# A change to a kernel

A Trainium2 kernel in raw Bass. Each change is traced through the code before it is run; then its result is given, and at the end why.

## The inputs

From the reference program:

~~~python
D_MODEL = 1024
BATCH = 1
SEQ = 256
DEPTH = 2
HEAD_DIM = 64
NA_HEADS = 8
DIFF_HEADS = 4
GQA_Q_HEADS = 8
GQA_KV_HEADS = 2
BRANCH_WIDTH = 512
N_BRANCHES = 3
D_FF = 2816
GRID_W = 64
NA_WIN_ROWS = 8
NA_WIN_COLS = 16
WINDOW = 128
BLOCK = 128
T5_BUCKETS = 32
T5_MAX_DIST = 128
T5_HEADS = DIFF_HEADS + GQA_Q_HEADS
NEG_INF = -1e30
EPS = 1e-6
PROJ_SPLITS = (
    NA_HEADS * HEAD_DIM, NA_HEADS * HEAD_DIM, NA_HEADS * HEAD_DIM,
    DIFF_HEADS * 2 * HEAD_DIM, DIFF_HEADS * 2 * HEAD_DIM, DIFF_HEADS * 2 * HEAD_DIM,
    GQA_Q_HEADS * HEAD_DIM, GQA_KV_HEADS * HEAD_DIM, GQA_KV_HEADS * HEAD_DIM,
)
W_IN_COLS = sum(PROJ_SPLITS)
PROJ_OFFSETS = tuple(sum(PROJ_SPLITS[:i + 1]) for i in range(len(PROJ_SPLITS) - 1))
DEPTH_2 = 1
CTX_LEN = 256
ATTN_HEADS = 8
ATTN_KV_HEADS = 2
GQA_GROUP = ATTN_HEADS // ATTN_KV_HEADS
RET_HEADS = 4
RET_QK_DIM = 64
RET_V_DIM = 128
ATTN_WIDTH = ATTN_HEADS * HEAD_DIM
RET_WIDTH = RET_HEADS * RET_V_DIM
PROJ_DIM = sum(PROJ_SIZES)
def setup_inputs(seed=0):
    out = dict(first_inputs(seed))
    for name, value in second_inputs(seed + 1).items():
        if name != "x":
            out[name + "_2"] = value
    return out
def setup_inputs(seed=0):
    import zlib
    import numpy as np
    out = dict(_drawn_inputs(seed))
    spreads = {}
    factors = {'b_gate': 8.0,
     'na_rpb': 3.671,
     'diff_subln_g': 3.543,
     'gqa_sink': 8.0,
     'b_ada_2': 5.007,
     'norm1_g_2': 3.627,
     'attn_q_norm_2': 8.0,
     'attn_k_norm_2': 8.0,
     'ret_gn_g_2': 5.542,
     'ret_gn_b_2': 8.0,
     'norm2_g_2': 3.077,
     'moe_b_grp_2': 8.0,
     'moe_b_exp_2': 7.673}
    for name, (base, spread) in spreads.items():
        noise = np.random.default_rng([zlib.crc32(name.encode()), seed]).standard_normal(out[name].shape)
        drawn = base * np.exp(spread * noise) if base else spread * noise
        out[name] = jnp.asarray(drawn.astype(out[name].dtype))
    for name, factor in factors.items():
        out[name] = (out[name] * factor).astype(out[name].dtype)
    return out
~~~

## The kernel

This version passes the check below. Parts that the changes do not touch are left out, as marked.

~~~python
import math
from contextlib import ExitStack
import numpy as np
import concourse.bass as bass
from concourse import mybir
ALU = mybir.AluOpType
ACT = mybir.ActivationFunctionType
F32 = mybir.dt.float32
FR = mybir.dt.float32r
U32 = mybir.dt.uint32
I32 = mybir.dt.int32
AX = mybir.AxisListType
P = 128
T = 256
TT = T // P
D = 1024
KD = D // P
DEPTH = 2
# ... lines 19 to 29 left out
SLOTS = 64
# ... lines 31 to 37 left out
RAW = 6
PAIRS = 4
PIECE = 1024
# ... lines 41 to 43 left out
CONST = {}
# ... lines 45 to 53 left out
VEC = {}
# ... lines 55 to 60 left out
def constants():
    c = np.zeros((P, CONST_N + 3 * P), np.float32)
    def put(name, a):
        at, n = CONST[name]
# ... lines 65 to 122 left out
LATE_BLOCK, LATE_TURNS = 1, 2
STORE_AT, REPEAT_AT, T5_AT, NA_AT = 20, (36, 42), 50, 56
NA_SHIFTS = 64
# ... lines 126 to 133 stand in the diff
    return j if 0 <= j < 24 and s != NORM_SPREAD else None
def turned_head(s):
# ... lines 136 to 153 left out
def stream_plan():
    plan = []
    def add(kind, key, c):
        plan.extend([(kind, key, c, 0), (kind, key, c, 1)])
    def ffn(key):
        for b in range(FF_BLOCKS + 1):
            if b < FF_BLOCKS:
                add("ffn_gate", key, b)
                add("ffn_up", key, b)
            if b:
                add("ffn_down", key, b - 1)
    for l in range(DEPTH):
        ffn((l, 0))
        for c in range(15):
            add("w_in", l, c)
        for s in range(MIX_STEPS):
            if s < 24:
                plan.append(("w_gate", l, s // 2, s % 2))
            j = merged_tile(s)
            if j is not None and j % 2 == 0:
                plan.append(("w_branch", l, j // 2, 0))
        for c in range(4):
            add("w_o", l, c)
        ffn((l, 1))
    for c in sorted(CHUNK_FIRST, key=CHUNK_FIRST.get):
        add("w_in2", 0, c)
    plan.extend(("w_out2", 0, c, half) for half in range(2) for c in OUT_ORDER[half])
    for pair in range(BLOCKS // 2):
# ... lines 182 to 188 stand in the diff
    def __call__(self, sem, n=1):
        self.seen[id(sem)] = self.seen.get(id(sem), 0) + n
# ... lines 191 to 199 left out
def build(nc, I, out):
    ctx = ExitStack()
    with ctx:
# ... lines 203 to 206 left out
        ps = ctx.enter_context(nc.psum_tensor("ps", [P, 8, 512], F32))
        with nc.sbuf_tensor("ring_over", [P, RING_OVER, LONG], F32) as ring_over:
            pass
        W = sb("W", [P, RAW, PIECE])
        WH = sb("WH", [P, PAIRS, PIECE], FR)
        WL = sb("WL", [P, PAIRS, PIECE], FR)
# ... lines 213 to 218 left out
        ones = sb("ones", [P, P])
        vec = sb("vec", [P, 256])
        eps = sb("eps", [P, 1])
# ... lines 222 to 230 left out
        subg = sb("subg", [P, 2])
# ... lines 232 to 261 left out
        def zone(*wanted):
            with ExitStack() as place_of:
                return [place_of.enter_context(nc.sbuf_tensor(*w)) for w in wanted]
        V, QK, yT, gT, Z, T5, S, PT, hh = zone(
# ... lines 266 to 268 left out
        _, ada_a, ada_b = zone(("V_only", [P, TT * 1152], F32), ("ada_a", [P, 2, PIECE], F32),
                               ("ada_b", [P, 2, PIECE], F32))
        ada_w = (ada_a, ada_b)
        mix_h = zone(("mix_h", [P, KD, T], FR))[0]
        mix_l = zone(("up_to_mix_l", [P, TT * 1152 + 22 * T], F32), ("mix_l", [P, KD, T], FR))[1]
        hid_h, hid_l = zone(("hid_h", [P, 2, 2 * T], FR), ("hid_l", [P, 2, 2 * T], FR))
        hT = zone(("gap", [P, ZONE // 4], F32), ("hT", [P, KD, T], F32))[1]
        h2h, h2l, XT, turned_place, Sel, Sel_a, SelW, SelW_a, SelT, sgE, hidE, hidT, yS, \
            place, slot, blocks, scan, first, ring_zone = zone(
            ("h2h", [P, TT, D], FR), ("h2l", [P, TT, D], FR), ("XT", [P, KD, QUAD * SLOTS], F32),
            ("turned_place", [P, LONG], F32),
            ("Sel", [P, TT, 2 * P], FR), ("Sel_a", [P, TT, 2 * P], F32), ("SelW", [P, 2, TT, P], F32),
# ... lines 281 to 292 left out
        lamrow = flat(T5[:, :, :])[:, 512:1024]
        lamprod = flat(T5[:, :, :])[:, 1024:1280]
        t5row = flat(T5[:, :, :])[0:12, 0:512]
# ... lines 296 to 301 stand in the diff
        Dm = gT[:, :, :].rearrange("p (h k) t -> p h k t", h=4)
        VR = flat(T5[:, :, :])[:, 0:2048].rearrange("p (a n) -> p a n", a=4)
        VA = flat(V[:, :, :])[:, 0:512].rearrange("p (a n) -> p a n", a=4)
# ... lines 305 to 308 left out
        def by_part(a, j):
            at = (j % 2) * 64
            return a[:, j // 2, :].rearrange("p (k m) -> p k m", k=KD)[:, :, at:at + 64]
        def const(name, rows=P):
            at, n = CONST[name]
            return C[0:rows, at:at + n]
        def col(name, k=0):
            return vec[:, VEC[name][0] + k:VEC[name][0] + k + 1]
        def cols(name):
            at, n = VEC[name]
            return vec[:, at:at + n]
# ... lines 320 to 322 left out
        na_scr = nc.dram_tensor("na_scr", (DEPTH * NA_H * NA_ROWS, P), F32, kind="Internal").ap()
        t5_scr = nc.dram_tensor("t5_scr", (12, 512), F32, kind="Internal").ap()
        na_rep = nc.dram_tensor("na_rep", (DEPTH * NA_H, NA_SHIFTS, NA_ROW), F32, kind="Internal").ap()
# ... lines 326 to 342 left out
        high_ready = ev("high_ready")
        low_ready = ev("low_ready")
# ... lines 345 to 371 left out
        pv_free = ev("head_outputs_copied")
        merge_ready = ev("branch_product_ready")
# ... lines 374 to 376 left out
        dn_factor = ev("head_factors_ready")
        dn_spread = ev("head_factors_spread")
        gate_ready = ev("tanh_ready")
        yn_ready = ev("diff_norm_ready")
# ... lines 381 to 439 left out
        ada_summed = ev("ada_summed")
        plan = stream_plan()
# ... lines 442 to 447 stand in the diff
        def piece_place(i):
            if i < moe_at:
                return W[:, i % RAW, :], raw_loaded[i % RAW], 16 * (i // RAW + 1)
# ... lines 451 to 458 left out
        def may_split(n, used, free=0, ahead=PAIRS - 1):
            if n >= len(split_at):
                return False
            return n < used + free or (n < used + ahead and split_at[n] - RAW < split_at[max(used - 3, 0)])
        def split_place(n):
            return WH[:, n % PAIRS, :], WL[:, n % PAIRS, :], n - PAIRS
        block = ctx.enter_context(nc.Block())
        def piece_source(kind, key, c, half):
            if kind == "ffn_down":
                w = I["ffn_w_down"][key[0], key[1]]
                at = (2 * c + half) * P
                return w[at:at + P, :].rearrange("(k p) n -> p k n", p=P)
            if kind == "w_branch":
                return I["w_branch"][key, c // 4].rearrange("(k p) n -> p k n", p=P)[:, :, (c % 4) * 256:(c % 4 + 1) * 256]
            if kind in ("ffn_gate", "ffn_up"):
# ... lines 474 to 485 left out
        def _(sp):
# ... lines 487 to 506 left out
            def load_ada(u):
                if ada_earlier(u) is not None and ada_earlier(u) < SUMMED_FROM:
                    sp.wait_ge(ada_used, ada_earlier(u) + 1)
                if ada_earlier(u) is not None and ada_earlier(u) >= SUMMED_FROM:
                    sp.wait_ge(ada_summed, ada_earlier(u) - SUMMED_FROM + 1)
                for l in range(DEPTH):
# ... lines 513 to 518 stand in the diff
                                 w[:, 4 * half:4 * half + 4, u * 256:(u + 1) * 256])\
                        .then_inc(ada_loaded[ada_buffer(u)], 16)
            def first_experts(pieces):
                for n in pieces:
                    if n == RING_RAW:
                        sp.wait_ge(pair_used, len(split_at))
# ... lines 525 to 534 left out
                    if n < RING_RAW:
                        last = max(moe_at - RAW + (slot - moe_at) % RAW for slot in (2 * n, 2 * n + 1))
                        sp.wait_ge(plain_used, plain_no[last] + 1)
                    kind, e, c, half = plan[moe_at + n]
                    src = piece_source(kind, e, c, half)
                    tile, loaded, _ = piece_place(moe_at + n)
                    sp.dma_start(tile.rearrange("p (k n) -> p k n", k=src.shape[1]), src).then_inc(loaded, 16)
            def stream(first, last):
                expert = {}
                for i in range(first, last):
# ... lines 545 to 557 left out
                    if back >= 0:
                        if back in split_no:
                            sp.wait_ge(low_ready, split_no[back] + 1)
# ... lines 561 to 565 left out
                    tile, loaded, _ = piece_place(i)
                    sp.dma_start(tile.rearrange("p (k n) -> p k n", k=src.shape[1]), src).then_inc(loaded, 16)
                    if plan[i] == ("w_in2", 0, CHUNK[ORDER[0]], 0):
                        sp.dma_start(moe_const[:, :], I["consts"][:, CONST_MOE:]).then_inc(moe_load, 16)
                        sp.wait_ge(m_ready, KD * DEPTH)
# ... lines 571 to 577 left out
            def store_bias_rows():
                sp.wait_ge(pad_load, 16)
                sp.dma_start(na_scr, padt[0:DEPTH * NA_H * NA_ROWS, :]).then_inc(scr, 16)
# ... lines 581 to 628 left out
        def _(pe):
            due = Due()
            turns = Turns()
            st = {"taken": 0, "pairs": 0, "ada": 0, "plain": 0}
            def mm(o, lhsT, rhs, start, stop, then=None, **kw):
                ins = nc.tensor.matmul(o, lhsT, rhs, start=start, stop=stop, skip_group_check=True, **kw)
                if then is not None:
                    ins.then_inc(then, 1)
                elif st["pairs"]:
                    ins.then_inc(pair_used, st["pairs"])
                    st["pairs"] = 0
                elif st["ada"]:
                    ins.then_inc(ada_used, st["ada"])
                    st["ada"] = 0
                elif st["plain"]:
                    ins.then_inc(plain_used, st["plain"])
                    st["plain"] = 0
                return ins
# ... lines 647 to 649 left out
            def mm3(o, stat, mov, start, stop, then=None):
                mm(o, stat[0], mov[0], start, False)
                mm(o, stat[0], mov[1], False, False)
                mm(o, stat[1], mov[0], False, stop, then=then)
# ... lines 654 to 659 left out
            def take(kind):
# ... lines 661 to 663 left out
                if i in split_no:
                    n = split_no[i]
                    pe.wait_ge(low_ready, n + 1)
# ... lines 667 to 670 left out
            def done_pair(n=1):
                st["pairs"] += n
            def done_plain(n=1):
                st["plain"] += n
            def at(w, a, n=P):
                return w[0][:, a:a + n], w[1][:, a:a + n]
# ... lines 677 to 704 left out
            def squares_by_strip():
                for k in range(KD):
                    if k % 2 == 0:
                        pe.wait_ge(sq_ready, due(sq_ready))
                    at = k % 4 * 32
# ... lines 710 to 756 left out
            def ffn(l, i):
                for b in range(FF_BLOCKS + 1):
                    if b < FF_BLOCKS:
                        two_tiles("ffn_gate", begin(), h_wait=b == 0, then=work_ready)
# ... lines 761 to 763 left out
                        two_tiles("ffn_up", begin(), then=work_ready)
# ... lines 765 to 820 left out
            for l in range(DEPTH):
                ffn(l, 0)
                proj = {}
                for c in range(15):
                    bank = begin()
                    if c not in (4, 5, 10, 11, 14):
                        two_tiles("w_in", bank, h_wait=c == 0, then=work_ready)
# ... lines 828 to 848 left out
                chunk = {}
                def scores(s):
                    branch = s // 8
# ... lines 852 to 854 left out
                    for q in range(TT):
                        for e in range(2):
                            i = s % 8 + e
                            if branch == 0:
                                qt_, kt_ = i // 2, 4 + i // 2
                            elif branch == 1:
# ... lines 861 to 863 left out
                            mm(ps[:, QK_BANK + e, q * T:(q + 1) * T], QK[e * 64:e * 64 + 64, qt_, q * P:(q + 1) * P],
                               QK[e * 64:e * 64 + 64, kt_, :], True, True, then=qk_first if q else None)
                def head_values(u):
                    branch, i = u // 8, u % 8
                    if i <= 1:
                        dve_did(proj[{0: 5, 1: 11, 2: 14}[branch]])
                    pe.wait_ge(pt_ready, 20 * l + (u + 1 if branch == 0 else 8 + i // 2 + 1 if branch == 1 else u - 3))
                    pe.wait_ge(pv_free, 12 * l + u // 2)
                    if u + 2 == NORM_SUMS + 1:
                        pe.wait_ge(dn_root, l + 1)
                    for k in range(2):
                        if branch == 1:
                            mm(ps[:, PV_BANK, 0:T], V[:, k, 512 + (i // 2) * P:512 + (i // 2 + 1) * P],
                               PT[:, 1, k * T:(k + 1) * T], k == 0, k == 1, then=pv_ready if k else None)
                            continue
                        for e in range(2):
                            vc = (i - 1 + e) * 64 if branch == 0 else 1024 + (i // 4) * 64
                            mm(ps[e * 64:e * 64 + 64, PV_BANK, 0:T], V[:, k, vc:vc + 64], PT[:, e, k * T:(k + 1) * T],
                               k == 0, k == 1, then=pv_ready if k and e else None)
                for s in range(MIX_STEPS):
                    if s < 24:
                        if s % 2 == 0:
                            scores(s)
                        i = s % 8
                        m = l * 12 + s // 2
                        if i % 2 == 0 and s >= 4:
                            pe.wait_ge(gate_scaled, m - 1)
                        w = take("w_gate")
                        for f in range(2):
                            for j in range(4):
                                last = i % 2 == 1 and j == 3
                                mm3(ps[:, m % 2, f * T:(f + 1) * T], at(w, j * 256 + f * P),
                                    h_at(4 * (i % 2) + j), i % 2 + f + j == 0, last,
                                    then=gate_done if f and last else None)
                        done_pair()
                    j = merged_tile(s)
                    if j is not None:
                        branch, i = j // 8, j % 8
                        if i == 0:
                            if branch == 1:
                                pe.wait_ge(yn_ready, due(yn_ready, 4))
                            else:
                                pe.wait_ge(pv_free, 12 * l + 4 * (branch + 1))
                        if i % 2 == 0:
                            chunk["b"] = take("w_branch")
                        if j == 0:
                            pe.wait_ge(work_free, turns.n)
# ... lines 911 to 921 stand in the diff
                    if 0 <= u < 24:
                        pe.wait_ge(p_ready, due(p_ready))
                    if turned_head(s) is not None:
# ... lines 925 to 933 left out
                    if s == NORM_SUMS:
                        pe.wait_ge(sq_ready, due(sq_ready))
                        for h in range(4):
                            mm(ps[h * 32:h * 32 + 32, PV_BANK, 0:T], ones[:, 0:32], QK[:, h, :], True, True,
                               then=dn_sums if h == 3 else None)
                    if s == NORM_SPREAD:
                        pe.wait_ge(dn_factor, l + 1)
                        pe.wait_ge(pv_free, 12 * l + 9)
# ... lines 942 to 948 stand in the diff
                    for half in range(2):
                        w = take("w_o")
                        for f in range(2):
                            for j in range(4):
# ... lines 953 to 955 left out
                                mm3(ps[:, c, f * T:(f + 1) * T], at(w, j * 256 + f * P),
                                    (mix_h[:, k, :], mix_l[:, k, :]), half + f + j == 0, k == KD - 1,
                                    then=acc_ready if f and k == KD - 1 else None)
                        done_pair()
# ... lines 960 to 962 left out
            def product(ws, bank, g, half):
# ... lines 964 to 966 left out
                for j in range(4):
# ... lines 968 to 972 left out
                    for f in rows:
                        mm3(bank[:, f * T:(f + 1) * T], at(w, j * 256 + f * P), (src[0][:, k, :], src[1][:, k, :]),
# ... lines 975 to 1003 left out
            held = {}
# ... lines 1005 to 1031 left out
            for s in range(19):
                if s < 16:
# ... lines 1034 to 1038 left out
                    if s >= 2:
                        pe.wait_ge(exps, 24 * DEPTH + s - 1)
# ... lines 1041 to 1097 left out
            def logits_and_squares(b):
# ... lines 1099 to 1102 left out
                for k in (2 * b, 2 * b + 1):
                    at = k % 2 * 64
# ... lines 1105 to 1107 left out
                for k in (2 * b, 2 * b + 1):
                    at = k % 4 * 32
                    mm(squares[at:at + 32, 0:T], ones[:, 0:32], mT[:, k, :], k < 4, k >= 4,
                       then=sum_ready if k == KD - 1 else None)
            for half in range(2):
                if half == 0:
                    dve_did(pv_idx[15])
                    pe.wait_ge(exps, 24 * DEPTH + 16)
                for c in OUT_ORDER[half]:
# ... lines 1117 to 1122 left out
                    for f in range(2):
                        if half == 0 and c == OUT_ORDER[0][3] and f == 1:
                            group_factors(root)
                        for j in range(4):
                            k = 4 * half + j
                            if half and c == OUT_ORDER[1][0] and f == 0:
                                pe.wait_ge(m_ready, KD * DEPTH + j + 1)
# ... lines 1130 to 1198 left out
            def hidden_product(kind, pair, x_idx=None):
                bank = begin()
                for j in range(2):
                    w = [take(kind) for e in range(2)]
                    for i in range(4):
                        k = 4 * j + i
                        for e in range(2):
                            if x_idx is not None and k % 2 + e == 0:
                                dve_did(x_idx - 3 + k // 2)
                            at = (pair % 2 * 2 + e) * SLOTS
# ... lines 1209 to 1219 left out
            def down_product():
# ... lines 1221 to 1224 left out
                for j in range(2):
                    w = [take("moe_down") for e in range(2)]
                    for c in (2 * j, 2 * j + 1):
                        for half in range(2):
                            at = (c % 2) * D + half * 512
# ... lines 1230 to 1271 left out
        def _(act):
            due = Due()
            turns = Turns()
            st = {"split": 0, "used": 0}
# ... lines 1276 to 1278 left out
            def halves(free=0, ahead=PAIRS - 1):
                while may_split(st["split"], st["used"], free, ahead):
                    n = st["split"]
                    i = split_at[n]
                    act.wait_ge(raw_loaded[i % RAW], 16 * (i // RAW + 1))
                    high, _, before = split_place(n)
                    if before >= 0:
                        act.wait_ge(pair_used, before + 1)
                    nc.scalar.activation(high, W[:, i % RAW, :], ACT.Copy).then_inc(high_ready, 1)
                    st["split"] += 1
            def used(n, ahead=PAIRS - 1):
                st["used"] += n
                halves(ahead=ahead)
# ... lines 1292 to 1314 left out
            def split_to(n):
                while st["split"] < n:
                    i = split_at[st["split"]]
                    act.wait_ge(raw_loaded[i % RAW], 16 * (i // RAW + 1))
                    high, _, before = split_place(st["split"])
                    act.wait_ge(pair_used, before + 1)
                    nc.scalar.activation(high, W[:, i % RAW, :], ACT.Copy).then_inc(high_ready, 1)
# ... lines 1322 to 1357 left out
            def set_up():
# ... lines 1359 to 1362 left out
                nc.scalar.activation(lf[:, :], dect[:, :], ACT.Ln, bias=1.0).then_inc(act_setup, 1)
# ... lines 1364 to 1395 left out
            def rows(tile, at, n, src):
                act.dma_start(vrow[at:at + n, tile, :], src).then_inc(loads, 16)
# ... lines 1398 to 1412 left out
            for l in range(DEPTH):
# ... lines 1414 to 1416 left out
                for c in range(15):
                    used(2)
                    act.wait_ge(work_ready, turns.n + 1)
                    turns.step()
                    if c == 0:
                        strips_out()
# ... lines 1423 to 1431 stand in the diff
                            for q in range(TT):
                                nc.scalar.activation(es[:, b, q:q + 1], sink[:, l * 8 + h:l * 8 + h + 1], ACT.Exp,
                                                     bias=nm[:, b, q:q + 1])
                        for q in range(TT):
                            ins = nc.scalar.activation(S[:, b, q * T:(q + 1) * T], S[:, b, q * T:(q + 1) * T], ACT.Exp,
                                                       bias=nm[:, b, q:q + 1], accum_out=sm[:, b, q:q + 1])
                        ins.then_inc(exps, 1)
                        if s % 2 == 1:
                            act.wait_ge(gate_scaled, due(gate_scaled))
                            for f in range(2):
                                t = s - 1 + f
                                g = gT[:, (t // 8 % 2) * 8 + t % 8, :]
                                ins = nc.scalar.activation(g, g, ACT.Tanh, bias=bgh[:, l * 24 + t:l * 24 + t + 1],
                                                           scale=0.5)
                            ins.then_inc(gate_ready, 1)
                    if s == NORM_SUMS:
                        act.wait_ge(pv_free, 12 * l + 8)
                        nc.scalar.activation(QK[:, 0:4, :], yT[:, 4:8, :], ACT.Square).then_inc(sq_ready, 1)
                    if turned_head(s) is not None:
                        act.wait_ge(turned, due(turned))
                        nc.scalar.activation(PT[:, turned_head(s) % 2, :], ps[:, TURN_BANK, :], ACT.Copy)\
# ... lines 1453 to 1467 stand in the diff
            split_to(in2_at + 4)
            def evac_wait(n):
# ... lines 1470 to 1475 left out
            def side(kind, piece):
                if kind == "ss":
                    n = 512 if piece in (0, 1) else 256
                    bank = look()
                    nc.scalar.activation(PT[:, piece % 2, 0:n], bank[:, 0:n], ACT.Sqrt, bias=eps[:, :],
                                                 scale=1.0 / HD).then_inc(rms, 1)
                turns.step()
            def decay(h):
# ... lines 1484 to 1486 left out
                nc.scalar.activation(ctxd, dist, ACT.Exp, bias=lf256[:, h:h + 1], scale=lf[:, h:h + 1])
                nc.scalar.activation(tmpD.rearrange("p (a t) -> p a t", a=2), dist, ACT.Exp,
                                     bias=lf256[:, 4 + h:5 + h], scale=dect[:, 4 + h:5 + h])
# ... lines 1490 to 1529 left out
            nc.scalar.activation(S[:, 0, 0:T], bank[:, 0:T], ACT.Sqrt, bias=eps[:, :], scale=1.0 / P).then_inc(rms, 1)
# ... lines 1531 to 1583 left out
            nc.scalar.activation(rstd_of[:, :], rstd_of[:, :], ACT.Sqrt, bias=eps[:, :], scale=1.0 / D)\
# ... lines 1585 to 1591 left out
        def _(dve):
            due = Due()
            turns = Turns()
            st = {"split": 0, "used": 0}
# ... lines 1596 to 1604 left out
            def link(ins):
                ins.then_inc(order, 1)
                dve.wait_ge(order, due(order))
            def rests(free=0, ahead=PAIRS - 1):
# ... lines 1609 to 1614 stand in the diff
                    st["split"] += 1
            def used(n, ahead=PAIRS - 1):
                st["used"] += n
                rests(ahead=ahead)
            def low(k, gain):
                dve.wait_ge(norm_h, due(norm_h))
                v.scalar_tensor_tensor(out=hl[:, k, :], in0=xT[:, k, :], scalar=gain(k), in1=hh[:, k, :].bitcast(F32),
                                       op0=ALU.mult, op1=ALU.subtract).then_inc(h_ready, 1)
# ... lines 1623 to 1627 left out
            def update_and_split(scale, gain):
                update(0, scale)
                update(1, scale)
                low(0, gain)
                low(1, gain)
                update(2, scale)
                low(2, gain)
                low(3, gain)
                update(3, scale)
                for k in range(4, KD):
                    low(k, gain)
# ... lines 1639 to 1651 left out
            def norm_factor():
                dve.wait_ge(rms, due(rms))
                v.reciprocal(rstd[:, :], rs[:, :]).then_inc(rstd_ready, 1)
# ... lines 1655 to 1659 left out
            def split_to(n):
                while st["split"] < n:
                    i = split_at[st["split"]]
                    dve.wait_ge(high_ready, st["split"] + 1)
                    high, low, _ = split_place(st["split"])
                    v.tensor_tensor(low, W[:, i % RAW, :], high.bitcast(F32), ALU.subtract).then_inc(low_ready, 1)
# ... lines 1666 to 1679 left out
            def modulate_context():
                gains()
                for b in range(5):
# ... lines 1683 to 1689 left out
                    if b:
                        dve.wait_ge(ctx_high, b)
                        v.tensor_tensor(hc_l[:, 2 * b - 2:2 * b, :], cT[:, 2 * b - 2:2 * b, :],
                                        hc_h[:, 2 * b - 2:2 * b, :].bitcast(F32), ALU.subtract).then_inc(ctx_low, 1)
# ... lines 1694 to 1696 left out
                v.tensor_copy(rt[:, 1, 0:1], eps[:, :]).then_inc(lrow_ready, 1)
# ... lines 1698 to 1756 left out
            def ada_columns(u):
# ... lines 1758 to 1761 left out
                bias = cols("b_ada")[:, 2 * u:2 * u + 2].rearrange("p (a n) -> p a n", n=1).to_broadcast([P, 2, 2])
                give(v.tensor_tensor(MOD[:, 2 * u:2 * u + 2, :], bank[:, 0:4].rearrange("p (a n) -> p a n", n=2),
                                     bias, ALU.add))
            def late_vectors():
# ... lines 1766 to 1777 left out
                v.tensor_copy(rt[:, 1, 0:1], eps[:, :]).then_inc(t5r, 1)
# ... lines 1779 to 1804 left out
            def ffn(l, i):
                for b in range(FF_BLOCKS):
# ... lines 1807 to 1822 left out
                    v.tensor_tensor(hid_l[:, b % 2, :], hid_f[:, b % 2, :], hid_h[:, b % 2, :].bitcast(F32),
                                    ALU.subtract).then_inc(hid_ready, 1)
# ... lines 1825 to 1847 left out
            v.memset(ones[:, :], 1.0).then_inc(setup, 1)
            link(v.memset(padt, 0.0))
            v.memset(eps_sq[:, :], EPS * EPS)
            v.memset(eps[:, :], EPS).then_inc(pad_ready, 1)
# ... lines 1852 to 1857 left out
            for b in range(4):
# ... lines 1859 to 1861 left out
                v.tensor_copy(rt[:, 0, b:b + 1], eps[:, :]).then_inc(x_tiles, 1)
# ... lines 1863 to 1866 left out
            for l in range(DEPTH):
# ... lines 1868 to 1871 left out
                for c in range(15):
# ... lines 1873 to 1883 left out
                    if c in (4, 5, 10, 11):
                        at = (c - 4) * 256 if c < 6 else 512 + (c - 10) * 256
# ... lines 1886 to 1889 left out
                    elif c == 14:
                        v.tensor_tensor(QK[:, 20, :], bank[:, 0:T], rstd[:, :], ALU.mult)
                        v.tensor_tensor(QK[0:64, 21, :], bank[64:128, 0:T], rstd[0:64, :], ALU.mult)
                        v.tensor_tensor(QK[64:128, 21, :], bank[0:64, 0:T], rstd[64:128, :], ALU.mult)
# ... lines 1894 to 1897 left out
                    else:
                        tile = {0: 0, 1: 2, 2: 4, 3: 6, 6: 8, 7: 10, 8: 12, 9: 14, 12: 16, 13: 18}[c]
                        scale = HD ** -0.5 if c in (0, 1, 6, 7, 12, 13) else 1.0
                        give(v.scalar_tensor_tensor(out=QK[:, tile:tile + 2, :], in0=by_two(bank), scalar=scale,
                                                    in1=factor_by_two(), op0=ALU.mult, op1=ALU.mult))
                for s in range(MIX_STEPS):
                    if s < 24:
                        branch, i, b = s // 8, s % 8, s % 4
                        dve.wait_ge(qk_first, due(qk_first))
                        bank = ps[:, QK_BANK + s % 2, :]
                        table_b = Z[:, i, :] if branch == 0 else T5[:, i // 2 if branch == 1 else 4 + i, :]
# ... lines 1909 to 1912 left out
                        link(v.tensor_reduce(mx[:, b, :], S[:, b, :].rearrange("p (a n) -> p a n", a=2), AX.X, ALU.max))
                        if branch == 2:
                            v.tensor_scalar(nm[:, b, :], mx[:, b, :], sink[:, l * 8 + i:l * 8 + i + 1], -1.0,
# ... lines 1916 to 1923 stand in the diff
                        bank = ps[:, MERGE_BANK + j % 2, :]
                        g = gT[:, (branch % 2) * 8 + i, :]
                        if branch == 0:
                            v.tensor_tensor(mT[:, i, :], bank[:, 0:T], g, ALU.mult).then_inc(merge_free, 1)
                            dve.wait_ge(merge_free, due(merge_free))
                        else:
# ... lines 1930 to 1932 left out
                            if branch == 2:
# ... lines 1934 to 1936 left out
                                    mixed_low(i - 1)
                            else:
                                link(ins)
# ... lines 1940 to 1955 stand in the diff
                            dve.wait_ge(gate_done, due(gate_done))
                            v.tensor_tensor(gT[:, (branch % 2) * 8 + i - 1:(branch % 2) * 8 + i + 1, :],
# ... lines 1958 to 1960 left out
                        if branch == 2:
                            link(v.tensor_tensor(sm[:, b, :], sm[:, b, :], es[:, b, :], ALU.add))
                        link(v.reciprocal(rc[:, b, :], sm[:, b, :]))
                        if branch == 1 and i % 2 == 1:
                            link(v.tensor_scalar(rc[:, b, :], rc[:, b, :], neglam[:, l:l + 1], None, ALU.mult))
                        for q in range(TT):
                            part = S[:, b, q * T:(q + 1) * T]
                            if branch == 1 and i % 2 == 1:
# ... lines 1969 to 1974 left out
                        if branch == 1 and i % 2 == 0:
                            dve.wait_ge(p_ready, l * 24 + s + 1)
                        if s % 2 == 1:
# ... lines 1978 to 1987 stand in the diff
                    update_and_split(0.5, lambda k: col("norm_g", (l + 1) * 24 + k))
                else:
# ... lines 1990 to 1993 left out
            def both(dst, swapped, src):
                v.tensor_copy(QK[0:64, swapped, :], src[64:128])
                return v.tensor_copy(QK[64:128, swapped, :], src[0:64])
            def side(kind, piece):
                n = 512 if piece in (0, 1, 4, 5) else 256
                r = raw[:, piece, 0:n]
                if kind == "ss":
# ... lines 2001 to 2003 left out
                    give(v.reciprocal(rr, rr))
                    given()
                    gain = qg[:, :] if piece < 2 else col("k_gain")
                    dst = QK[:, 4, :] if piece == 3 else r
                    ins = v.scalar_tensor_tensor(out=dst, in0=r, scalar=gain, in1=rr, op0=ALU.mult, op1=ALU.mult)
                    if piece == 3:
                        link(ins)
                        both(4, 6, QK[:, 4, :])
# ... lines 2012 to 2036 left out
            for p, g in enumerate(ORDER):
# ... lines 2038 to 2048 left out
                elif g <= 10:
                    a = 2 if g in (7, 9) else 0
                    at = 0 if g in (7, 8) else 256
# ... lines 2052 to 2068 left out
            for s in range(19):
                if s < 16:
# ... lines 2071 to 2078 left out
                    v.tensor_copy(rt[:, 2, 0:1], eps[:, :]).then_inc(ret_a, 1)
                    if -1 <= s - RESIDUAL_AT - 1 < KD:
                        normed_residual(s - RESIDUAL_AT - 1)
                if 0 <= s - 1 < 16:
                    b = (s - 1) % 4
                    dve.wait_ge(exps, due(exps))
                    v.reciprocal(rc[:, b, 0:1], sm[:, b, 0:1]).then_inc(rc_ready, 1)
# ... lines 2086 to 2111 left out
            for h in range(4):
                v.scalar_tensor_tensor(out=yT[:, 4 + h, :], in0=mT[:, h, :], scalar=col("gn_b", h),
                                       in1=QK[:, 14 + h, :], op0=ALU.add, op1=ALU.mult).then_inc(m_ready, 1)
# ... lines 2115 to 2129 left out
            v.reciprocal(rtok[:, :], rstd_of[:, :]).then_inc(rtok_ready, 1)
# ... lines 2131 to 2180 left out
            v.tensor_tensor(args[:, :, 4:5], best[:, 1, :, 1:2], best[:, 1, :, 0:1], ALU.subtract).then_inc(route_a, 1)
# ... lines 2182 to 2213 left out
            def block_table():
# ... lines 2215 to 2253 left out
                v.tensor_copy(rt[:, 3, 0:1], eps[:, :]).then_inc(table_ready, 1)
# ... lines 2255 to 2378 left out
            v.reciprocal(lamt[:, 0:TT], rstd_of[:, :]).then_inc(last_norm, 1)
            dve.wait_ge(last_norm, 1)
            for q in range(2):
                v.scalar_tensor_tensor(out=otok[:, 0, q * 512:(q + 1) * 512], in0=ps[:, q, :],
                                       scalar=lamt[:, 0:1], in1=final_rows[:, q * 512:(q + 1) * 512],
# ... lines 2384 to 2390 stand in the diff
          "ret_decay_fwd_2", "ret_decay_bwd_2", "ret_gn_g_2", "ret_gn_b_2", "w_out_2", "norm2_g_2", "moe_w_grp_2",
          "moe_b_grp_2", "moe_w_exp_2", "moe_b_exp_2", "moe_w_gate_2", "moe_w_up_2", "moe_w_down_2",
          "final_norm_g_2"]
# ... lines 2394 to 2407 left out
~~~

## The check

Each version is built for the chip and then run in the instruction-level simulator with its race detector on. The run must end, and the outputs must be finite and agree with the reference within bounds. A version can fail by a data race, a semaphore race, a deadlock, NaN or inf, wrong values, a read of memory that it has not written, or a refusal by the build. The simulator fills memory that was never written with NaN and refuses most reads of bytes that still belong to an earlier tile. The race detector takes semaphore waits and drains, with what follows from them, as order. Queue order serves between TensorE's matmuls and transposes, except in the row-tile case below; on another engine it does not order a compute instruction's write after an earlier compute instruction's read, whatever the distance. It also counts as data races, when nothing orders them, two engines on one PSUM bank and 32-partition quadrant, reads included; two matmuls from different row tiles of one tiling mode into one bank and quadrant; and two Pool instructions in which different Q7 cores both read or both write the same 16 partitions, the cores being counted from each operand's start partition. A wait on an engine's compute instruction covers its earlier compute instructions. Most reads of SBUF or PSUM bytes last written under another tensor's name are refused, padding included.

## Change 1, to the kernel above

~~~diff
--- before.py
+++ after.py
@@ -126,8 +126,6 @@
 MIX_STEPS = 37
 NORM_SUMS, NORM_SPREAD = 18, 20
 QK_BANK, TURN_BANK, PV_BANK, MERGE_BANK = 2, 4, 5, 6
-MIX_HALVES = (28, 31)
-MIX_RESTS = (29, 32)
 SPREAD_BANKS = (PV_BANK, MERGE_BANK, MERGE_BANK + 1, 1)
 def merged_tile(s):
     j = s - 12 if s < NORM_SPREAD else s - 13
@@ -182,7 +180,7 @@
         for kind in ("moe_gate", "moe_up", "moe_down"):
             plan.extend((kind, 2 * pair + e, j, 0) for j in range(2) for e in range(2))
     return plan
-SPLIT = ("ffn_gate", "ffn_up", "ffn_down", "w_in", "w_gate", "w_in2", "w_o")
+SPLIT = ("ffn_gate", "ffn_up", "ffn_down", "w_in", "w_gate", "w_branch", "w_in2", "w_o")
 class Due:
     def __init__(self):
         self.seen = {}
@@ -296,6 +294,9 @@
         bucket = flat(T5[:, :, :])[0:32, 1280:1792]
         ada_row = PT[:, 1, :].rearrange("p (a n) -> p a n", a=2)
         cT = gT[:, 8:16, :]
+        _, QK_r, yT_r = zone(("before_QK", [P, TT * 1152], F32), ("QK_r", [P, 22, T], FR), ("yT_r", [P, 12, T], FR))
+        y_high = (*(yT_r[:, k, :] for k in range(4)), *(QK_r[:, 12 + k, :] for k in range(4)), *(yT_r[:, 8 + k, :] for k in range(4)))
+        y_low = (*(QK_r[:, 4 + k, :] for k in range(4)), *(yT_r[:, 4 + k, :] for k in range(4)), *(QK_r[:, 16 + k, :] for k in range(4)))
         nT = flat(T5[:, :, :])[:, 0:2048].rearrange("p (k t) -> p k t", k=KD)
         hc_l = zone(("up_to_yT", [P, TT * 1152 + 22 * T], F32), ("hc_l", [P, KD, T], FR))[1]
         hc_h = zone(("up_to_VR", [P, TT * 1152 + 50 * T + NA_H * 6 * 64 + 2048], F32), ("hc_h", [P, KD, T], FR))[1]
@@ -442,6 +443,10 @@
         split_at = [i for i, piece in enumerate(plan) if piece[0] in SPLIT]
         split_no = {i: n for n, i in enumerate(split_at)}
         plain_no = {i: n for n, i in enumerate(i for i in range(len(plan)) if i not in split_no)}
+        pool_first = [split_no[plan.index(("w_gate", l, 0, 0))] for l in range(DEPTH)]
+        pool_last = [split_no[plan.index(("w_branch", l, 11, 0))] for l in range(DEPTH)]
+        def split_by_pool(n):
+            return any(pool_first[l] <= n <= pool_last[l] for l in range(DEPTH))
         in2_at = split_no[plan.index(("w_in2", 0, CHUNK[ORDER[0]], 0))]
         moe_at = plan.index(("moe_gate", 0, 0, 0))
         rest_at = plan.index(("moe_gate", COMMON, 0, 0))
@@ -513,6 +518,7 @@
                     if u == first_ada(l, 1):
                         sp.wait_ge(qk_free, 24 * (l + 1))
                         sp.wait_ge(yn_ready, 4 * (l + 1))
+                        sp.wait_ge(merge_ready, 24 * l + 16)
                 w = I["w_ada_2"][0].rearrange("(k p) n -> p k n", p=P)
                 for half in range(2):
                     sp.dma_start(ada_w[ada_buffer(u)][:, half, :].rearrange("p (k n) -> p k n", k=4),
@@ -911,11 +917,11 @@
                         if j >= 2:
                             pe.wait_ge(merge_free, 24 * l + j - 1)
                         for k in range(4):
-                            mm(ps[:, MERGE_BANK + j % 2, 0:T],
-                               chunk["b"][:, k * 256 + (i % 2) * P:k * 256 + (i % 2 + 1) * P],
-                               yT[:, branch * 4 + k, :], k == 0, k == 3, then=merge_ready if k == 3 else None)
+                            mm3(ps[:, MERGE_BANK + j % 2, 0:T], at(chunk["b"], k * 256 + (i % 2) * P),
+                                (y_high[branch * 4 + k], y_low[branch * 4 + k]), k == 0, k == 3,
+                                then=merge_ready if k == 3 else None)
                         if i % 2 == 1:
-                            done_plain()
+                            done_pair()
                     if value_heads(s) is not None:
                         head_values(value_heads(s))
                     u = s - 1
@@ -942,7 +948,7 @@
                         pe.wait_ge(merge_free, 24 * l + 8)
                         pe.wait_ge(gate_scaled, 12 * l + 10)
                         for h in range(4):
-                            mm(ps[:, SPREAD_BANKS[h], 0:T], ones[h * 32:h * 32 + 1, :], QK[h * 32:h * 32 + 1, 5, :],
+                            mm(ps[:, SPREAD_BANKS[h], 0:T], ones[h * 32:h * 32 + 1, :], QK[h * 32:h * 32 + 1, 8, :],
                                True, True, then=dn_spread)
                 pe.wait_ge(pt_ready, due(pt_ready))
                 for c in range(4):
@@ -1423,9 +1429,10 @@
                     if c == 1:
                         root()
                 for s in range(MIX_STEPS):
+                    j = merged_tile(s)
+                    used((s < 24) + (j is not None and j % 2 == 0))
                     if s < 24:
                         b = s % 4
-                        used(1)
                         act.wait_ge(smax, due(smax))
                         if s >= 16:
                             h = s - 16
@@ -1453,15 +1460,12 @@
                             .then_inc(pt_ready, 1)
                     if s == NORM_SUMS:
                         act.wait_ge(dn_sums, due(dn_sums))
-                        nc.scalar.activation(QK[:, 5, :], ps[:, PV_BANK, 0:T], ACT.Sqrt, bias=eps[:, :],
+                        nc.scalar.activation(QK[:, 8, :], ps[:, PV_BANK, 0:T], ACT.Sqrt, bias=eps[:, :],
                                              scale=1.0 / P).then_inc(dn_root, 1)
-                    if s in MIX_HALVES:
-                        used(1, ahead=0)
-                    j = merged_tile(s)
                     if j is not None and j >= 16:
                         act.wait_ge(m_ready, due(m_ready))
                         nc.scalar.activation(mix_h[:, j - 16, :], mT[:, j - 16, :], ACT.Copy).then_inc(mix_high, 1)
-                used(2, ahead=0)
+                used(4, ahead=0)
                 round_and_square(lambda k: col("norm_g", l * 24 + 16 + k), mixed=True)
                 ffn(l, 1)
             block_squares()
@@ -1609,6 +1613,11 @@
                 while may_split(st["split"], st["used"], free, ahead):
                     n = st["split"]
                     i = split_at[n]
+                    if split_by_pool(n):
+                        st["split"] += 1
+                        continue
+                    if n and split_by_pool(n - 1):
+                        dve.wait_ge(low_ready, n)
                     dve.wait_ge(high_ready, n + 1)
                     high, low, _ = split_place(n)
                     v.tensor_tensor(low, W[:, i % RAW, :], high.bitcast(F32), ALU.subtract).then_inc(low_ready, 1)
@@ -1916,8 +1925,8 @@
                                                      ALU.max, ALU.mult).then_inc(smax, 1)
                         else:
                             v.tensor_scalar(nm[:, b, :], mx[:, b, :], -1.0, None, ALU.mult).then_inc(smax, 1)
-                        used(1)
                     j = merged_tile(s)
+                    used((s < 24) + (j is not None and j % 2 == 0))
                     if j is not None:
                         branch, i = j // 8, j % 8
                         dve.wait_ge(merge_ready, due(merge_ready))
@@ -1940,16 +1949,28 @@
                     u = value_heads(s)
                     if u is not None:
                         dve.wait_ge(pv_ready, due(pv_ready))
-                        v.tensor_copy(yT[:, u // 2, :], ps[:, PV_BANK, 0:T]).then_inc(pv_free, 1)
+                        if u // 8 == 1:
+                            v.tensor_copy(yT[:, u // 2, :], ps[:, PV_BANK, 0:T]).then_inc(pv_free, 1)
+                        else:
+                            link(v.tensor_copy(y_high[u // 2], ps[:, PV_BANK, 0:T]))
+                            v.tensor_tensor(y_low[u // 2], ps[:, PV_BANK, 0:T], yT[:, u // 2, :], ALU.subtract)\
+                                .then_inc(pv_free, 1)
                     if s == NORM_SUMS + 1:
                         dve.wait_ge(dn_root, due(dn_root))
-                        v.reciprocal(QK[:, 5, :], QK[:, 5, :]).then_inc(dn_factor, 1)
+                        v.reciprocal(QK[:, 8, :], QK[:, 8, :]).then_inc(dn_factor, 1)
                     if s == NORM_SPREAD:
                         for h in range(4):
                             dve.wait_ge(dn_spread, due(dn_spread))
-                            v.scalar_tensor_tensor(out=yT[:, 4 + h, :], in0=yT[:, 4 + h, :], scalar=subg[:, l:l + 1],
-                                                   in1=ps[:, SPREAD_BANKS[h], 0:T],
-                                                   op0=ALU.mult, op1=ALU.mult).then_inc(yn_ready, 1)
+                            ins = v.scalar_tensor_tensor(out=yT[:, 4 + h, :], in0=yT[:, 4 + h, :],
+                                                         scalar=subg[:, l:l + 1], in1=ps[:, SPREAD_BANKS[h], 0:T],
+                                                         op0=ALU.mult, op1=ALU.mult)
+                        link(ins)
+                        for h in range(4):
+                            ins = v.tensor_copy(y_high[4 + h], yT[:, 4 + h, :])
+                        link(ins)
+                        for h in range(4):
+                            v.tensor_tensor(y_low[4 + h], yT[:, 4 + h, :], QK[:, 12 + h, :], ALU.subtract)\
+                                .then_inc(yn_ready, 1)
                     if s < 24:
                         branch, i, b = s // 8, s % 8, s % 4
                         if s % 2 == 1:
@@ -1978,10 +1999,8 @@
                             dve.wait_ge(gate_ready, due(gate_ready))
                             g = flat(gT[:, (branch % 2) * 8 + i - 1:(branch % 2) * 8 + i + 1, :])
                             link(v.tensor_scalar(g, g, 0.5, 0.5, ALU.mult, ALU.add))
-                    if s in MIX_RESTS:
-                        used(1, ahead=0)
                 mixed_low(KD - 1)
-                used(2, ahead=0)
+                used(4, ahead=0)
                 update_mixed(1.0, lambda k: col("norm_g", l * 24 + 16 + k))
                 ffn(l, 1)
                 if l + 1 < DEPTH:
@@ -2384,7 +2403,13 @@
                                        op0=ALU.mult, op1=ALU.mult).then_inc(otile, 1)
         @block.gpsimd
         def _(pool):
-            pass
+            for l in range(DEPTH):
+                pool.wait_ge(low_ready, pool_first[l])
+                for n in range(pool_first[l], pool_last[l] + 1):
+                    pool.wait_ge(high_ready, n + 1)
+                    high, low, _ = split_place(n)
+                    nc.gpsimd.tensor_tensor(low, W[:, split_at[n] % RAW, :], high.bitcast(F32), ALU.subtract)\
+                        .then_inc(low_ready, 1)
 _NAMES = ["x", "w_in", "w_branch", "w_gate", "b_gate", "w_o", "norm_g", "final_g", "ffn_w_gate", "ffn_w_up",
           "ffn_w_down", "na_rpb", "diff_lambda", "diff_subln_g", "gqa_sink", "rel_bias_table", "c_2", "ctx_2",
           "c_ctx_2", "w_ada_2", "b_ada_2", "norm1_g_2", "w_in_2", "attn_q_norm_2", "attn_k_norm_2",
~~~

### Trace

1. Hunks in order.
 - `MIX_HALVES` and `MIX_RESTS` are removed.
 - `w_branch` joins `SPLIT`.
 - New zone views `QK_r` [P,22,T] and `yT_r` [P,12,T], dtype FR, are placed with `y_high` and `y_low`.
 - `pool_first`, `pool_last` and `split_by_pool` are new.
 - SP gains `merge_ready >= 24*l + 16` before an ada load.
 - PE uses `mm3` for the branch product and `done_pair`; the spread operand moves from QK tile 5 to tile 8.
 - ACT and DVE change their `used` counts; the root goes to tile 8.
 - DVE skips the Pool's pieces, and writes `y_high` and `y_low` after head values and after the spread.
 - Pool gets a body that makes low halves and increments `low_ready`.

2. Piece numbering. Per layer the plan holds 24 `w_gate` and 12 `w_branch` pieces between `w_in` and `w_o`, so `pool_first..pool_last` is 36 contiguous split numbers. `done_plain()` goes from the branch product and `w_branch` leaves `plain_no`, so `plain_used` and `plain_no` shrink together. The source is 4 x 256 = 1024 columns, one piece.

3. Can DVE and Pool increments of `low_ready` mix? Pool starts with `pool.wait_ge(low_ready, pool_first[l])`, which is the count of all split pieces before it. DVE resumes behind `dve.wait_ge(low_ready, n)` with n = `pool_last + 1`, so Pool's 36 increments have arrived. The two phases are disjoint; no semaphore race.

4. Can Pool overwrite a WL slot that PE still reads? Piece n uses slot n % 4. ACT waits `pair_used >= n - 3` before it writes high n, and Pool waits `high_ready >= n + 1`, so PE's use of n-4 is covered. Every Pool operand starts at partition 0 and lies in SBUF, so each Q7 core keeps to its own 16 partitions. The Trainium skill bars GpSimd from PSUM, and none is touched here.

5. Does the earlier `used` make a cycle? At s = 12 ACT counts two pieces and may split up to index used+2, which needs `pair_used >= used - 1`, that is, `w_gate` of s = 12 done. Its increment rides on the first unsignalled matmul of j = 0. That matmul waits `pv_free >= 12*l + 4` and its own low half, which was counted already. At s = 21 the j = 8 product waits for four `yn_ready` from DVE step 20, none of which needs ACT step 21. At s = 31 (j = 18, chunk 9) DVE may reach the first `w_o` piece, index `pool_last+1`. Its high half needs chunk 8 done, which is signalled by the first matmul of j = 18; that needs merges through j = 16, done at DVE step 29. At the end, `used(4, ahead=0)` gives 36 + 4 against the former 24 + 1 + 1 + 2 without `w_branch`, so four `w_o` pieces are counted in both. Index `pool_last+4` waits for chunk 11, whose increment rides on the first `w_o` matmul. No cycle appears in the printed lines.

6. The ada buffers. Behind 2304 columns of V they cover QK tiles 0-7 and 8-15. New readers there are `y_low` of branch 0 (tiles 4-7) and `y_high` of branch 1 (tiles 12-15). `sp.wait_ge(merge_ready, 24 * l + 16)` follows the last of those products. `y_low` of branch 2 uses tiles 16-19, outside both buffers. Where that load stands in the SP stream is left out.

7. Tile 8 for the norm factor. Branch 1 queries (w_in chunk 6) fill tiles 8 and 9; the branch 1 scores at s = 8 are long past at s = 18. ACT's `dn_sums` wait follows those PE instructions. The reciprocal follows through `dn_root`, and the spread at s = 20 through `dn_factor`. Tile 8 is written as `QK` and read as `QK`, under one name.

8. The new y tiles at their writers. For head u = 1, u // 2 = 0 and u // 8 = 0, so the else arm runs:
 `link(v.tensor_copy(y_high[u // 2], ps[:, PV_BANK, 0:T]))`
 `y_high[0]` is `yT_r[:, 0, :]`. Next comes
 `v.tensor_tensor(y_low[u // 2], ps[:, PV_BANK, 0:T], yT[:, u // 2, :], ALU.subtract)`.
 There is one PSUM input and one SBUF input, which the skill's PSUM page allows. `link` makes DVE wait for the copy, so the order is sound.

9. Under which name are those bytes read? Is `yT_r` a view of `yT`? The line `_, QK_r, yT_r = zone(("before_QK", ...), ("QK_r", [P, 22, T], FR), ("yT_r", [P, 12, T], FR))` calls `nc.sbuf_tensor` anew, so `yT_r` is a separate tensor with its own name. Its offset is 2304 + 5632 columns, the same as the `up_to_yT` pad used for `hc_l`, so it lies exactly on `yT`. The copy therefore makes tile 0 bytes last written as `yT_r`, and the subtract reads them as `yT`. The check refuses most reads of bytes last written under another tensor's name.

10. Does any line make that read legal? Elsewhere the rounded half is read back on its own tensor: `hh[:, k, :].bitcast(F32)`, `high.bitcast(F32)`, `hid_h[:, b % 2, :].bitcast(F32)`. The new subtract uses no bitcast of `y_high`; it names `yT`. Nothing writes `yT` tile 0 between the two instructions. The refusal is met at the first head pair of layer 0, on any schedule.

11. The spread repeats it: `v.tensor_copy(y_high[4 + h], ...)` writes `QK_r` tile 12 + h, then `v.tensor_tensor(y_low[4 + h], yT[:, 4 + h, :], QK[:, 12 + h, :], ...)` reads `QK`. Its other input, `yT` tile 4 + h, was last written as `yT`, so that half is clean. The PE reads through `y_high` and `y_low` use the writers' names.

12. Weighing. Order, slot reuse and counting hold in the printed lines. The name mismatch of steps 9 and 11 is certain and comes early, before any branch product or output. The forecast is a refused read in layer 0, at DVE's first head-value subtract.

Verdict before the run: it reads memory that it has not written, or goes out of bounds (chance of passing: 4 in 100).

### Result

The version read memory that it had not written, or went out of bounds.

~~~text
RuntimeError: Attempt to read data for sbuf tensor yT (id: 60) accessed memory that's potentially conflicting with
  - yT_r (line 262, 
~~~

## Trying a fix

Steps 9 and 11 found it: `yT_r` against `yT` (id 60), message cut after line 262. Each subtract must read `y_high` bitcast. Separately, at s = 13 `done_pair()` counts `w_gate` before the older, still-read `w_branch`; that count must wait for the product.

~~~diff
--- before.py
+++ after.py
@@ -902,5 +902,6 @@
                                     h_at(4 * (i % 2) + j), i % 2 + f + j == 0, last,
                                     then=gate_done if f and last else None)
-                        done_pair()
+                        if merged_tile(s) is None or merged_tile(s) % 2 == 0:
+                            done_pair()
                     j = merged_tile(s)
                     if j is not None:
@@ -922,5 +923,5 @@
                                 then=merge_ready if k == 3 else None)
                         if i % 2 == 1:
-                            done_pair()
+                            done_pair(1 + (s < 24))
                     if value_heads(s) is not None:
                         head_values(value_heads(s))
@@ -1954,5 +1955,5 @@
                         else:
                             link(v.tensor_copy(y_high[u // 2], ps[:, PV_BANK, 0:T]))
-                            v.tensor_tensor(y_low[u // 2], ps[:, PV_BANK, 0:T], yT[:, u // 2, :], ALU.subtract)\
+                            v.tensor_tensor(y_low[u // 2], ps[:, PV_BANK, 0:T], y_high[u // 2].bitcast(F32), ALU.subtract)\
                                 .then_inc(pv_free, 1)
                     if s == NORM_SUMS + 1:
@@ -1970,5 +1971,5 @@
                         link(ins)
                         for h in range(4):
-                            v.tensor_tensor(y_low[4 + h], yT[:, 4 + h, :], QK[:, 12 + h, :], ALU.subtract)\
+                            v.tensor_tensor(y_low[4 + h], yT[:, 4 + h, :], y_high[4 + h].bitcast(F32), ALU.subtract)\
                                 .then_inc(yn_ready, 1)
                     if s < 24:
~~~

Both subtracts now read under the writer's name. An odd j with s < 24 releases the gate and branch pieces together, so `pair_used` follows plan order. At s = 13 the count rides on the head values, at s = 22 likely on the next gate matmul; both need only earlier ACT steps, so no cycle appears. The chief risk is the left-out place of the ada load, whose new `merge_ready` wait could stall SP before pieces still needed. Chance of passing: 66 in 100.

The patched version passed the check.

The run confirms the patch as a whole; the `done_pair` hunks had no run of their own, and nothing was run on a chip. By the code the release hunks remove the slot race; the two subtract hunks read the same bytes under the writer's name, so for that read a chip would do the same as before and only the check is satisfied. It gives up releasing that step's gate while an odd-j product runs, order the count needs. "At s = 13 the count rides on the head values" guesses at the unprinted `value_heads`, and the ada load's place is left out too.

## Why change 1 failed

The rule comes from the check's text: most reads of bytes last written under another tensor's name are refused. Before the change these lines had one name: the head values were written and read as `yT`, although `hc_l` and `mix_l` lay over the same bytes for other uses. `link` already orders copy and subtract, so this read would not harm a chip; only the checker objects.

The second rule is that a counter which frees ring slots must rise in the order of the pieces. Before the change `w_branch` counted on `plain_used`, so `pair_used` saw only pieces finished in order. Afterwards, in offsets from `pool_first`, chunk 0 is 13 and the gate of s = 13 is 14. That gate's increment makes 14, which frees offset 17 to overwrite 13 while j = 1 still reads it: a race, harmful on a chip too, seen in the code and shown by no run.

The trace in hindsight. The forecast before the run was right; steps 8 to 10 decided it and hold.

Step 4 is false: "so PE's use of n-4 is covered". Counted from `pool_first`, `pair_used` reaches 14 at s = 13, on the first matmul of j = 1, while 11 more matmuls of that product read offset 13. At `used` = 15 `may_split` allows offset 17, whose wait is 14. Step 12's "Order, slot reuse and counting hold" falls with it.

Step 7 leans on left-out tile indices for the branch 1 scores; step 8's u = 1 leans on the unprinted `value_heads`. The refusal settles the naming doubt, not the race. The patched version's pass shows that its release order builds no deadlock.

To carry over. When a second tensor is laid over an old one, check that every read uses the name under which its bytes were last written. When a piece used over two steps joins a counted ring, check that no later piece's release is counted before its own.
